# A change to a kernel

A Trainium2 kernel in Tile. Each change is traced through the code before it is run; then its result is given, and at the end why.

## The inputs

From the reference program:

~~~python
D_MODEL = 1024
BATCH = 1
SEQ = 512
DEPTH = 1
CHUNK = 64
MIX_A_WIDTH = D_MODEL // 2
MIX_B_WIDTH = D_MODEL - MIX_A_WIDTH
A_GROUPS = 8
A_GROUP_DIM = MIX_A_WIDTH // A_GROUPS
A_BLOCK = 128
B_HEADS = 8
B_HEAD_DIM = MIX_B_WIDTH // B_HEADS
B_LEFT_CHUNKS = 8
B_BAND = (B_LEFT_CHUNKS + 1) * CHUNK
REL_CLIP = 128
PEER_HEADS = 8
PEER_NKEYS = 128
PEER_EXPERTS = PEER_NKEYS * PEER_NKEYS
PEER_QDIM = 256
PEER_HALF = PEER_QDIM // 2
PEER_TOPK = 16
PEER_TOKEN_BLOCK = 128
IN_COLS = 2 * MIX_A_WIDTH + 3 * MIX_B_WIDTH
EPS = 1e-6
NEG_INF = -1e30
kernel_name = "hybrid_gmlp_chunkattn_peer_block"
_drawn_inputs = setup_inputs
def setup_inputs(seed: int = 0) -> dict:
    key = jax.random.key(seed)
    ks = jax.random.split(key, 16)
    f32 = jnp.float32
    nrm = lambda k, shape, sc: jax.random.normal(k, shape, f32) * sc
    return {
        "x": nrm(ks[0], (BATCH, SEQ, D_MODEL), 1.0),
        "ln_mix_g": 1.0 + nrm(ks[1], (DEPTH, D_MODEL), 0.02),
        "w_in": nrm(ks[2], (DEPTH, D_MODEL, IN_COLS), D_MODEL ** -0.5),
        "gmlp_norm_g": 1.0 + nrm(ks[3], (DEPTH, MIX_A_WIDTH), 0.02),
        "gmlp_w_s": nrm(ks[4], (DEPTH, A_GROUPS, A_BLOCK, A_BLOCK), A_BLOCK ** -0.5),
        "gmlp_b_s": 1.0 + nrm(ks[5], (DEPTH, A_GROUPS, A_BLOCK), 0.1),
        "q_norm_g": 1.0 + nrm(ks[6], (DEPTH, B_HEAD_DIM), 0.02),
        "k_norm_g": 1.0 + nrm(ks[7], (DEPTH, B_HEAD_DIM), 0.02),
        "rel_bias": nrm(ks[8], (DEPTH, B_HEADS, 2 * REL_CLIP + 1), 0.1),
        "w_out": nrm(ks[9], (DEPTH, D_MODEL, D_MODEL), D_MODEL ** -0.5),
        "ln_ffn_g": 1.0 + nrm(ks[10], (DEPTH, D_MODEL), 0.02),
        "peer_w_query": nrm(ks[11], (DEPTH, D_MODEL, PEER_HEADS * PEER_QDIM), D_MODEL ** -0.5),
        "peer_sub_keys": nrm(ks[12], (DEPTH, PEER_HEADS, 2, PEER_NKEYS, PEER_HALF), PEER_HALF ** -0.5),
        "peer_u": nrm(ks[13], (DEPTH, PEER_EXPERTS, D_MODEL), D_MODEL ** -0.5),
        "peer_v": nrm(ks[14], (DEPTH, PEER_EXPERTS, D_MODEL), 0.1),
    }
def setup_inputs(seed=0):
    import zlib
    import numpy as np
    out = dict(_drawn_inputs(seed))
    spreads = {}
    factors = {'ln_mix_g': 3.742,
     'gmlp_norm_g': 23.152,
     'q_norm_g': 8.0,
     'k_norm_g': 8.0,
     'rel_bias': 23.138,
     'ln_ffn_g': 64.0,
     'gmlp_b_s': 3.573}
    for name, (base, spread) in spreads.items():
        noise = np.random.default_rng([zlib.crc32(name.encode()), seed]).standard_normal(out[name].shape)
        drawn = base * np.exp(spread * noise) if base else spread * noise
        out[name] = __import__('jax').numpy.asarray(drawn.astype(out[name].dtype))
    for name, factor in factors.items():
        out[name] = (out[name] * factor).astype(out[name].dtype)
    return out
~~~

## The kernel

This version passes the check below.

~~~python
import itertools
from contextlib import ExitStack
import concourse.bass as bass
import concourse.tile as tile
from concourse import mybir
from concourse.masks import make_identity
F32 = mybir.dt.float32
F32R = mybir.dt.float32r
BF16 = mybir.dt.bfloat16
I32 = mybir.dt.int32
U32 = mybir.dt.uint32
AF = mybir.ActivationFunctionType
ALU = mybir.AluOpType
AX = mybir.AxisListType
PSUM = bass.MemoryType.PSUM
DRAM = bass.MemoryType.DRAM
P = 128
D = 1024
S = 512
TT = S // P
KT = D // P
WA = 512
HB = 8
NH = 8
TOPK = 16
NK = 128
CH = 256
EPS = 1e-6
LOW = -3.0e38
NPAIR = [TOPK // (i + 1) for i in range(TOPK)]
NCAND = sum(NPAIR)
POFF = [sum(NPAIR[:i]) for i in range(TOPK)]
GT = 1
ND = TT - GT
T0 = GT * P
NDT = ND * P
NB = 128
BC = 2
NCHK = NB // BC
RAW, HI, LO, ROW = 3, 5, 5, 4
AHEAD = 20
FILL = 1
SLACK = 4
PRIO = 400
GB = 4
TC = 8
TG = 32
NG = NDT // TG
BH = 32
def bcast_rows(ap, n):
    return bass.AP(tensor=ap.tensor, offset=ap.offset, ap=[[0, P], [1, n]])
def hybrid_block(tc, x, ln1, w_in, gng, wsT, bsb, qkg, bias, w_out, ln2c, ln2, wq, skT, uT, ud, vd, out, dbg=None):
    nc = tc.nc
    dbg = dbg or {}
    ctx = ExitStack()
    with ctx:
        const = ctx.enter_context(tc.tile_pool(name="const", bufs=1))
        wst = ctx.enter_context(tc.tile_pool(name="wst", bufs=2))
        ps_u = ctx.enter_context(tc.tile_pool(name="ps_u", bufs=2, space=PSUM))
        ps_a = ctx.enter_context(tc.tile_pool(name="ps_a", bufs=6, space=PSUM))
        dram = ctx.enter_context(tc.tile_pool(name="dram", bufs=1, space=DRAM))
        def pu():
            return ps_u.tile([P, 512], F32, name="pu", tag="pu")
        def pa():
            return ps_a.tile([P, 512], F32, name="pa", tag="pa")
        def big(tag, dt, bufs):
            return wst.tile([P, 1024], dt, name=tag, tag=tag, bufs=bufs)
        ident = const.tile([P, P], F32, name="ident")
        make_identity(nc, ident)
        iota_k = const.tile([P, P], F32, name="iota_k")
        nc.gpsimd.iota(iota_k, pattern=[[1, P]], base=0, channel_multiplier=0,
                       allow_small_or_imprecise_dtypes=True)
        def load_split(src, **dims):
            raw = big("raw", F32, RAW)
            hi = big("hi", F32R, HI)
            lo = big("lo", F32R, LO)
            fold = (lambda v: v.rearrange("p (a b) -> p a b", **dims)) if dims else (lambda v: v)
            nc.sync.dma_start(fold(raw), src)
            nc.scalar.activation(hi, raw, AF.Copy)
            nc.vector.tensor_tensor(lo, raw, hi.bitcast(F32), op=ALU.subtract)
            return fold(hi), fold(lo)
        def chunk_of(w, c):
            n = 1024 // CH
            parts = [load_split(w[j * n * P:(j + 1) * n * P, c * CH:(c + 1) * CH]
                                .rearrange("(k p) n -> p k n", p=P), b=CH) for j in range(KT // n)]
            def at(k, cols=slice(0, CH)):
                return tuple(v[:, k % n, cols] for v in parts[k // n])
            return at
        def mm3(ps, lh, rh, first, last):
            nc.tensor.matmul(ps, lh[0], rh[0], start=first, stop=False)
            nc.tensor.matmul(ps, lh[0], rh[1], start=False, stop=False)
            nc.tensor.matmul(ps, lh[1], rh[0], start=False, stop=last)
        def rms_scale(pool, ss, n, w):
            r = pool.tile([P, w], F32, name="rstd", tag=f"rstd{w}", bufs=2)
            nc.vector.tensor_scalar(r, ss, 1.0 / n, EPS, op0=ALU.mult, op1=ALU.add)
            nc.scalar.activation(r, r, AF.Sqrt)
            nc.vector.reciprocal(r, r)
            return r
        def norm_transposed(pool, tiles, gcol, hi, lo, junk_pool):
            xs = []
            for t in range(TT):
                ss = junk_pool.tile([P, 1], F32, name="ss", tag="ss", bufs=4)
                junk = junk_pool.tile([P, D], BF16, name="junk", tag="junk", bufs=2)
                nc.scalar.activation(junk, tiles[t], AF.Square, accum_out=ss)
                r = rms_scale(junk_pool, ss, D, 1)
                xt = junk_pool.tile([P, D], F32, name="xs", tag="xs", bufs=4)
                nc.vector.tensor_scalar(xt, tiles[t], r, None, op0=ALU.mult)
                xs.append(xt)
            for k in range(KT):
                ps = pa()
                for t in range(TT):
                    nc.tensor.transpose(ps[:, t * P:(t + 1) * P], xs[t][:, k * P:(k + 1) * P], ident)
                nc.scalar.activation(hi[:, k, :], ps, AF.Copy, scale=gcol[:, k:k + 1])
                nc.vector.scalar_tensor_tensor(lo[:, k, :], ps, gcol[:, k:k + 1], hi[:, k, :].bitcast(F32),
                                               op0=ALU.mult, op1=ALU.subtract)
            return xs
        x_r = x.rearrange("(t p) d -> t p d", p=P)
        out_r = out.rearrange("(t p) d -> t p d", p=P)
        g1c = const.tile([P, KT], F32, name="g1c")
        nc.sync.dma_start(g1c, ln1)
        g2c = const.tile([P, KT], F32, name="g2c")
        nc.sync.dma_start(g2c, ln2c)
        qkgt = const.tile([P, 2], F32, name="qkgt")
        nc.sync.dma_start(qkgt, qkg)
        xm_ctx = ExitStack()
        xm = xm_ctx.enter_context(tc.tile_pool(name="xm", bufs=1))
        xh = xm.tile([P, KT, S], F32R, name="xh")
        xl = xm.tile([P, KT, S], F32R, name="xl")
        mh = xm.tile([P, KT, S], F32R, name="mh")
        ml = xm.tile([P, KT, S], F32R, name="ml")
        pre_ctx = ExitStack()
        pre = pre_ctx.enter_context(tc.tile_pool(name="pre", bufs=1))
        qkT = pre.tile([P, 8, S], F32, name="qkT")
        v_sb = [pre.tile([P, WA], F32, name=f"v_sb{t}") for t in range(TT)]
        vn = [pre.tile([P, WA], F32, name=f"vn{t}") for t in range(TT)]
        ugT = pre.tile([P, 4, S], F32, name="ugT")
        def token_major(col, evac):
            w = chunk_of(w_in, col // CH)
            for t in range(TT):
                ps = pu()
                tok = slice(t * P, (t + 1) * P)
                for k in range(KT):
                    mm3(ps[:, :CH], (xh[:, k, tok], xl[:, k, tok]), w(k), k == 0, k == KT - 1)
                evac(t, ps[:, :CH])
        with tc.tile_pool(name="prea", bufs=1) as prea:
            x_t = []
            for t in range(TT):
                xt = prea.tile([P, D], F32, name="x_t", tag="xq", bufs=4)
                nc.sync.dma_start(xt, x_r[t])
                x_t.append(xt)
            norm_transposed(prea, x_t, g1c, xh, xl, prea)
            qk = [prea.tile([P, D], F32, name="qk", tag="xq", bufs=4) for t in range(TT)]
            for c in range(4):
                token_major(2 * WA + c * CH,
                            lambda t, ps: nc.scalar.copy(qk[t][:, c * CH:(c + 1) * CH], ps))
            for t in range(TT):
                sq = prea.tile([P, D], F32, name="sq", tag="xs", bufs=4)
                nc.scalar.activation(sq, qk[t], AF.Square)
                ss = prea.tile([P, 16], F32, name="ssh", tag="ssh", bufs=2)
                nc.vector.reduce_sum(ss, sq.rearrange("p (h d) -> p h d", d=64), axis=AX.X)
                r = rms_scale(prea, ss, 64, 16)
                qn = prea.tile([P, D], F32, name="qn", tag="xs", bufs=4)
                nc.vector.tensor_tensor(qn.rearrange("p (h d) -> p h d", d=64),
                                        qk[t].rearrange("p (h d) -> p h d", d=64),
                                        r[:, :, None].to_broadcast([P, 16, 64]), op=ALU.mult)
                for half in range(2):
                    ps = pa()
                    for j in range(4):
                        nc.tensor.transpose(ps[:, j * P:(j + 1) * P],
                                            qn[:, (4 * half + j) * P:(4 * half + j + 1) * P], ident)
                    nc.scalar.activation(qkT[:, 4 * half:4 * half + 4, t * P:(t + 1) * P],
                                         ps.rearrange("p (j t) -> p j t", t=P), AF.Copy,
                                         scale=qkgt[:, half:half + 1])
            for c in range(2):
                token_major(4 * WA + c * CH,
                            lambda t, ps: nc.scalar.copy(v_sb[t][:, c * CH:(c + 1) * CH], ps))
        with tc.tile_pool(name="preb", bufs=1) as preb:
            wst_t = preb.tile([P, 8, P], F32, name="wst_t")
            nc.sync.dma_start(wst_t, wsT)
            nc.gpsimd.memset(wst_t[64:128, :, 0:64], 0.0)
            bst = preb.tile([P, 4, P], F32, name="bst")
            nc.sync.dma_start(bst, bsb)
            gngt = preb.tile([P, WA], F32, name="gngt")
            nc.gpsimd.dma_start(gngt, bcast_rows(gng, WA))
            def rows_of(h):
                return slice((h % 2) * 64, (h % 2) * 64 + 64)
            bts, pes, pTs, pvs = {}, {}, {}, {}
            def scores(h, t):
                if t == 0:
                    bt = preb.tile([P, S], F32, name="bt", tag="bt", bufs=2)
                    nc.sync.dma_start(bt, bias[h])
                    nc.gpsimd.memset(bt[0:64, 448:512], -1.0e30)
                    bts[h] = bt
                rows = rows_of(h)
                nk = (t + 1) * P
                ps = pa()
                nc.tensor.matmul(ps[:, :nk], qkT[rows, h // 2, t * P:(t + 1) * P],
                                 qkT[rows, 4 + h // 2, :nk], start=True, stop=True)
                sc = preb.tile([P, S], F32, name="sc", tag="sc", bufs=2)
                nc.vector.scalar_tensor_tensor(sc[:, :nk], ps[:, :nk], 0.125, bts[h][:, S - nk:],
                                               op0=ALU.mult, op1=ALU.add)
                st = preb.tile([P, 4], F32, name="st", tag="st", bufs=4)
                nc.vector.tensor_reduce(st[:, 0:1], sc[:, :nk], axis=AX.X, op=ALU.max, negate=True)
                pe = preb.tile([P, S], F32, name="pe", tag="pe", bufs=3)
                nc.scalar.activation(pe[:, :nk], sc[:, :nk], AF.Exp, bias=st[:, 0:1], accum_out=st[:, 1:2])
                nc.vector.reciprocal(st[:, 2:3], st[:, 1:2])
                nc.vector.tensor_scalar(pe[:, :nk], pe[:, :nk], st[:, 2:3], None, op0=ALU.mult)
                pes[h, t] = pe
            def transposed(h, t):
                pe = pes.pop((h, t))
                nk = (t + 1) * P
                pt = pa()
                for j in range(t + 1):
                    nc.tensor.transpose(pt[:, j * P:(j + 1) * P], pe[:, j * P:(j + 1) * P], ident)
                pT = preb.tile([P, S], F32, name="pT", tag="pT", bufs=2)
                nc.scalar.copy(pT[:, :nk], pt[:, :nk])
                pTs[h, t] = pT
            def values(h, t):
                if h % 2 == 0 and t == 0:
                    pvs[h // 2] = pa()
                pv = pvs[h // 2]
                pT = pTs.pop((h, t))
                for j in range(t + 1):
                    nc.tensor.matmul(pv[rows_of(h), t * P:(t + 1) * P], v_sb[j][:, h * 64:(h + 1) * 64],
                                     pT[:, j * P:(j + 1) * P], start=j == 0, stop=j == t)
                if h % 2 == 1 and t == TT - 1:
                    k = 4 + h // 2
                    nc.scalar.activation(mh[:, k, :], pv, AF.Copy)
                    nc.vector.tensor_tensor(ml[:, k, :], pv, mh[:, k, :].bitcast(F32), op=ALU.subtract)
            def gate_values():
                for c in range(2):
                    w = chunk_of(w_in, (WA + c * CH) // CH)
                    for t in range(TT):
                        ps = pu()
                        tok = slice(t * P, (t + 1) * P)
                        for k in range(KT):
                            mm3(ps[:, :CH], (xh[:, k, tok], xl[:, k, tok]), w(k), k == 0, k == KT - 1)
                        nc.scalar.activation(vn[t][:, c * CH:(c + 1) * CH], ps[:, :CH], AF.Gelu_apprx_tanh)
                        yield
                for t in range(TT):
                    ss = preb.tile([P, 1], F32, name="ss", tag="ss", bufs=4)
                    junk = preb.tile([P, WA], BF16, name="junk", tag="junk", bufs=2)
                    nc.scalar.activation(junk, vn[t], AF.Square, accum_out=ss)
                    r = rms_scale(preb, ss, WA, 1)
                    nc.vector.scalar_tensor_tensor(vn[t], vn[t], r, gngt, op0=ALU.mult, op1=ALU.mult)
            def gated():
                for c in range(2):
                    w = chunk_of(w_in, c)
                    for m in range(2):
                        ps = pu()
                        for k in range(KT):
                            mm3(ps, w(k, slice(m * P, (m + 1) * P)), (xh[:, k, :], xl[:, k, :]),
                                k == 0, k == KT - 1)
                            if k % 4 == 3:
                                yield
                        nc.scalar.activation(ugT[:, 2 * c + m, :], ps, AF.Gelu_apprx_tanh)
            def spatial():
                for t in range(TT):
                    ps = pa()
                    for g in range(8):
                        nc.tensor.matmul(ps[(g % 2) * 64:(g % 2) * 64 + 64, (g // 2) * P:(g // 2 + 1) * P],
                                         vn[t][:, g * 64:(g + 1) * 64], wst_t[:, g, :], start=True, stop=True)
                    a = preb.tile([P, 4, P], F32, name="a", tag="a", bufs=2)
                    nc.vector.tensor_tensor(a, ps.rearrange("p (g i) -> p g i", i=P), bst, op=ALU.add)
                    tok = slice(t * P, (t + 1) * P)
                    nc.vector.tensor_tensor(a, a, ugT[:, :, tok], op=ALU.mult)
                    nc.scalar.activation(mh[:, 0:4, tok], a, AF.Copy)
                    nc.vector.tensor_tensor(ml[:, 0:4, tok], a, mh[:, 0:4, tok].bitcast(F32), op=ALU.subtract)
                    yield
            for _ in itertools.chain(gate_values(), gated()):
                pass
            fill = spatial()
            steps = [(h, t) for h in range(HB) for t in range(TT)]
            for i in range(len(steps) + 3):
                if i < len(steps):
                    scores(*steps[i])
                if 0 <= i - 2 < len(steps):
                    transposed(*steps[i - 2])
                next(fill, None)
                if 0 <= i - 3 < len(steps):
                    values(*steps[i - 3])
            for _ in fill:
                pass
        pre_ctx.close()
        xbp = ctx.enter_context(tc.tile_pool(name="xbp", bufs=1, side="right"))
        xbh = xbp.tile([P, KT, S], F32R, name="xbh")
        xbl = xbp.tile([P, KT, S], F32R, name="xbl")
        x2d = dram.tile([TT, P, D], F32, name="x2d")
        xbd = dram.tile([P, D], F32, name="xbd")
        with tc.tile_pool(name="prec", bufs=1) as preb:
            x2 = []
            for t in range(TT):
                xt = preb.tile([P, D], F32, name="x2", tag="x2", bufs=TT)
                nc.sync.dma_start(xt, x_r[t])
                x2.append(xt)
            for c in range(D // CH):
                w = chunk_of(w_out, c)
                for t in range(TT):
                    ps = pu()
                    tok = slice(t * P, (t + 1) * P)
                    for k in range(KT):
                        mm3(ps[:, :CH], (mh[:, k, tok], ml[:, k, tok]), w(k), k == 0, k == KT - 1)
                    cs = slice(c * CH, (c + 1) * CH)
                    nc.vector.tensor_tensor(x2[t][:, cs], x2[t][:, cs], ps[:, :CH], op=ALU.add)
            for t in range(TT):
                nc.sync.dma_start(x2d[t], x2[t])
            g2row = preb.tile([P, D], F32, name="g2row")
            nc.gpsimd.dma_start(g2row, bcast_rows(ln2, D))
            xs = norm_transposed(preb, x2, g2c, xbh, xbl, preb)
            nc.vector.tensor_tensor(xs[0], xs[0], g2row, op=ALU.mult)
            nc.sync.dma_start(xbd, xs[0])
        xm_ctx.close()
        rt = ctx.enter_context(tc.tile_pool(name="rt", bufs=1))
        eidx = rt.tile([P, TT, NH * TOPK], F32, name="eidx")
        gate = rt.tile([P, TT, NH * TOPK], F32, name="gate")
        eint = rt.tile([P, NH * TOPK], I32, name="eint")
        hw = rt.tile([P, NH * TOPK], F32, name="hw")
        actp = ctx.enter_context(tc.tile_pool(name="actp", bufs=1, side="right"))
        acts = {}
        def first_product(c):
            act = actp.tile([P, BC, NDT], F32, name="act", tag="act", bufs=AHEAD + 1)
            for b in range(BC):
                hi, lo = load_split(uT[c * BC + b], b=P)
                ps = pu()
                for k in range(KT):
                    mm3(ps[:, :NDT], (hi[:, k, :], lo[:, k, :]),
                        (xbh[:, k, T0:], xbl[:, k, T0:]), k == 0, k == KT - 1)
                nc.scalar.activation(act[:, b, :], ps[:, :NDT], AF.Gelu_apprx_tanh)
            acts[c] = act
        routing = ExitStack()
        rq = routing.enter_context(tc.tile_pool(name="rq", bufs=1))
        bits = rq.tile([P, 6], U32, name="bits")
        for i in range(6):
            nc.vector.memset(bits[:, i:i + 1], 1 << i)
        def top16(val, pos, src, scratch):
            nc.vector.max(val[:, 0:8], src)
            nc.vector.max_index(pos[:, 0:8], val[:, 0:8], src)
            nc.vector.match_replace(scratch, val[:, 0:8], src, LOW)
            nc.vector.max(val[:, 8:16], scratch)
            nc.vector.max_index(pos[:, 8:16], val[:, 8:16], scratch)
        for h in range(NH):
            w = chunk_of(wq, h)
            skt = rq.tile([P, 2, NK], F32, name="skt", tag="skt", bufs=2)
            nc.sync.dma_start(skt, skT[:, 2 * h:2 * h + 2, :])
            top = rq.tile([P, 2, TT, 2, TOPK], F32, name="top", tag="top", bufs=2)
            pos = rq.tile([P, TT, 2, TOPK], U32, name="pos", tag="pos", bufs=2)
            for p2 in range(2):
                ps = pa()
                for k in range(KT):
                    mm3(ps, w(k, slice(p2 * P, (p2 + 1) * P)), (xbh[:, k, :], xbl[:, k, :]),
                        k == 0, k == KT - 1)
                qt = rq.tile([P, S], F32, name="qt", tag="qt", bufs=2)
                nc.scalar.copy(qt, ps)
                sp = pa()
                for t in range(TT):
                    nc.tensor.matmul(sp[:, t * P:(t + 1) * P], qt[:, t * P:(t + 1) * P],
                                     skt[:, p2, :], start=True, stop=True)
                sc = rq.tile([P, TT, NK], F32, name="scr", tag="scr", bufs=2)
                nc.scalar.copy(sc, sp.rearrange("p (t n) -> p t n", n=NK))
                for t in range(TT):
                    rep = rq.tile([P, NK], F32, name="rep", tag="rep", bufs=2)
                    top16(top[:, 0, t, p2, :], pos[:, t, p2, :], sc[:, t, :], rep)
            nc.vector.tensor_scalar(top[:, 1, :, 0, :], pos[:, :, 0, :], float(NK), None, op0=ALU.mult)
            nc.vector.tensor_copy(top[:, 1, :, 1, :], pos[:, :, 1, :])
            cand = rq.tile([P, 2, TT, NCAND], F32, name="cand", tag="cand", bufs=2)
            a = top.rearrange("p a t q r -> p (a t) q r")
            c = cand.rearrange("p a t n -> p (a t) n")
            for i in range(8):
                n = NPAIR[i]
                nc.vector.tensor_tensor(c[:, :, POFF[i]:POFF[i] + n], a[:, :, 1, 0:n],
                                        a[:, :, 0, i:i + 1].to_broadcast([P, 2 * TT, n]), op=ALU.add)
            nc.vector.tensor_tensor(c[:, :, POFF[8]:NCAND], a[:, :, 0, 8:16],
                                    a[:, :, 1, 0:1].to_broadcast([P, 2 * TT, 8]), op=ALU.add)
            best = rq.tile([P, TT, TOPK], F32, name="best", tag="best", bufs=2)
            bpos = rq.tile([P, TT, TOPK], U32, name="bpos", tag="bpos", bufs=2)
            for t in range(TT):
                rep = rq.tile([P, NCAND], F32, name="rep2", tag="rep2", bufs=2)
                top16(best[:, t, :], bpos[:, t, :], cand[:, 0, t, :], rep)
            mask = rq.tile([P, 6, TT * TOPK], U32, name="mask", tag="mask", bufs=1)
            nc.vector.tensor_tensor(mask, bpos.rearrange("p t k -> p (t k)")[:, None, :]
                                    .to_broadcast([P, 6, TT * TOPK]),
                                    bits[:, :, None].to_broadcast([P, 6, TT * TOPK]), op=ALU.bitwise_and)
            mask = mask.rearrange("p l (t k) -> p l t k", k=TOPK)
            tree = rq.tile([P, TT, TOPK, 32], F32, name="tree", tag="tree", bufs=1)
            nc.scalar.copy(tree, cand[:, 1, :, None, 0:32].to_broadcast([P, TT, TOPK, 32]))
            for i in reversed(range(6)):
                if i == 5:
                    n = NCAND - 32
                    other = cand[:, 1, :, None, 32:NCAND].to_broadcast([P, TT, TOPK, n])
                else:
                    n = 1 << i
                    other = tree[:, :, :, n:2 * n]
                nc.vector.copy_predicated(tree[:, :, :, 0:n],
                                          mask[:, i, :, :, None].to_broadcast([P, TT, TOPK, n]), other)
            hs = slice(h * TOPK, (h + 1) * TOPK)
            nc.vector.tensor_copy(eidx[:, :, hs], tree[:, :, :, 0])
            ex = rq.tile([P, TT, TOPK], F32, name="ex", tag="ex", bufs=2)
            nc.vector.tensor_tensor(ex, best, best[:, :, 0:1].to_broadcast([P, TT, TOPK]), op=ALU.subtract)
            nc.scalar.activation(ex, ex, AF.Exp)
            zs = rq.tile([P, TT], F32, name="zs", tag="zs", bufs=2)
            nc.vector.reduce_sum(zs, ex, axis=AX.X)
            nc.vector.reciprocal(zs, zs)
            nc.vector.tensor_tensor(gate[:, :, hs], ex, zs[:, :, None].to_broadcast([P, TT, TOPK]),
                                    op=ALU.mult)
            for _ in range(FILL):
                first_product(len(acts))
        nc.vector.tensor_copy(eint, eidx[:, 0, :])
        routing.close()
        if "eidx" in dbg:
            nc.sync.dma_start(dbg["eidx"], eidx)
            nc.sync.dma_start(dbg["gate"], gate)
        gd = dram.tile([NB // GB, P, NG, GB * TG], F32, name="gd")
        gp_ctx = ExitStack()
        gp = gp_ctx.enter_context(tc.tile_pool(name="gp", bufs=1))
        def gates_of(t):
            ei = gp.tile([P, NH * TOPK], I32, name="ei", tag="ei", bufs=1)
            ii = gp.tile([P, 2, NH * TOPK], I32, name="ii", tag="ii", bufs=1)
            ff = gp.tile([P, 2, NH * TOPK], F32, name="ff", tag="ff", bufs=1)
            nc.vector.tensor_copy(ei, eidx[:, t, :])
            nc.vector.tensor_scalar(ii[:, 0, :], ei, 7, None, op0=ALU.logical_shift_right)
            nc.vector.tensor_scalar(ii[:, 1, :], ei, NK - 1, None, op0=ALU.bitwise_and)
            nc.vector.tensor_copy(ff, ii)
            ps = pa()
            nc.tensor.transpose(ps[:, 0:P], ff[:, 0, :], ident)
            nc.tensor.transpose(ps[:, P:2 * P], ff[:, 1, :], ident)
            nc.tensor.transpose(ps[:, 2 * P:3 * P], gate[:, t, :], ident)
            it = ps[:, 0:2 * P].rearrange("p (a t) -> p a t", a=2)
            gt = gp.tile([P, P], F32, name="gt", tag="gt", bufs=2)
            nc.scalar.copy(gt, ps[:, 2 * P:3 * P])
            return it, gt
        def gate_chunk(t, c, g, sts):
            it, gt = g
            ts_ = slice(c * TC, (c + 1) * TC)
            full = [P, TC, P]
            am = gp.tile([P, TC, P], F32, name="am", tag="am", bufs=2)
            bm = gp.tile([P, TC, P], F32, name="bm", tag="bm", bufs=2)
            io = iota_k[:, None, :].to_broadcast(full)
            nc.vector.tensor_tensor(bm, io, it[:, 1, ts_, None].to_broadcast(full), op=ALU.is_equal)
            nc.gpsimd.tensor_tensor(bm, bm, gt[:, ts_, None].to_broadcast(full), op=ALU.mult)
            nc.vector.tensor_tensor(am, io, it[:, 0, ts_, None].to_broadcast(full), op=ALU.is_equal)
            for q in range(TC // 4):
                ps = pa()
                for i in range(4):
                    nc.tensor.matmul(ps[:, i * P:(i + 1) * P], am[:, 4 * q + i, :], bm[:, 4 * q + i, :],
                                     start=True, stop=True)
                pv = ps.rearrange("p (t b) -> p b t", b=NB)
                t0 = (c * TC + 4 * q) % TG
                for x, st in enumerate(sts):
                    nc.scalar.copy(st[:, :, t0:t0 + 4], pv[:, x * BH:(x + 1) * BH, :])
        done = 0
        for t in range(GT, TT):
            g = gates_of(t)
            for n in range(P // TG):
                sts = [gp.tile([P, BH, TG], F32, name="gst", tag="gst", bufs=5) for _ in range(NB // BH)]
                for c in range(TG // TC):
                    gate_chunk(t, n * (TG // TC) + c, g, sts)
                    done += 1
                    while len(acts) < min(AHEAD, NH * FILL + (AHEAD - NH * FILL) * done // (ND * P // TC)):
                        first_product(len(acts))
                for x, st in enumerate(sts):
                    qs = slice(x * BH // GB, (x + 1) * BH // GB)
                    nc.sync.dma_start(gd[qs, :, (t - GT) * (P // TG) + n, :].rearrange("q p f -> p q f"),
                                      st.rearrange("p (q b) t -> p q (b t)", b=GB))
        gp_ctx.close()
        ep = ctx.enter_context(tc.tile_pool(name="ep", bufs=1))
        xb0 = ep.tile([P, D], F32, name="xb0")
        nc.sync.dma_start(xb0, xbd)
        acc0 = ep.tile([P, D], F32, name="acc0")
        nc.sync.dma_start(acc0, x2d[0])
        def gather_u(j):
            row = ep.tile([P, D], F32, name="row", tag="row", bufs=ROW)
            nc.gpsimd.indirect_dma_start(out=row, out_offset=None, in_=ud,
                                         in_offset=bass.IndirectOffsetOnAxis(ap=eint[:, j:j + 1], axis=0))
            nc.vector.scalar_tensor_tensor(row, row, 1.0, xb0, op0=ALU.mult, op1=ALU.mult,
                                           accum_out=hw[:, j:j + 1])
            if j % TOPK == TOPK - 1:
                hs = slice(j + 1 - TOPK, j + 1)
                nc.scalar.activation(hw[:, hs], hw[:, hs], AF.Gelu_apprx_tanh)
                nc.vector.tensor_tensor(hw[:, hs], hw[:, hs], gate[:, 0, hs], op=ALU.mult)
        def gather_v(j):
            row = ep.tile([P, D], F32, name="row", tag="row", bufs=ROW)
            nc.gpsimd.indirect_dma_start(out=row, out_offset=None, in_=vd,
                                         in_offset=bass.IndirectOffsetOnAxis(ap=eint[:, j:j + 1], axis=0))
            nc.vector.scalar_tensor_tensor(acc0, row, hw[:, j:j + 1], acc0, op0=ALU.mult, op1=ALU.add)
        gathers = []
        for h in range(NH + 1):
            for j in range(TOPK):
                if h < NH:
                    gathers.append((gather_u, h * TOPK + j))
                if h > 0:
                    gathers.append((gather_v, (h - 1) * TOPK + j))
        def gather_some(n):
            for _ in range(min(n, len(gathers))):
                f, j = gathers.pop(0)
                f(j)
        accs = [[pa() for _ in range(2)] for _ in range(ND)]
        gcs = {}
        def second_product(c):
            if (c * BC) % GB == 0:
                gc = ep.tile([P, NG, GB, TG], F32, name="gc", tag="gc", bufs=2)
                nc.sync.dma_start(gc.rearrange("p n b t -> p (n b t)"),
                                  gd[c * BC // GB].rearrange("p n f -> p (n f)"))
                gcs[0] = gc
            gc = gcs[0]
            w = [load_split(vd.rearrange("(a b) d -> a b d", b=NB)[:, c * BC + b, :]) for b in range(BC)]
            act = acts.pop(c)
            wh = ep.tile([P, BC, NDT], F32R, name="wh", tag="wh", bufs=2)
            wl = ep.tile([P, BC, NDT], F32R, name="wl", tag="wl", bufs=2)
            for b in range(BC):
                bb = (c * BC + b) % GB
                av = act[:, b, :].rearrange("p (n t) -> p n t", t=TG)
                nc.vector.tensor_tensor(av, av, gc[:, :, bb, :], op=ALU.mult)
            nc.scalar.activation(wh, act, AF.Copy)
            mark = nc.vector.tensor_tensor(wl, act, wh.bitcast(F32), op=ALU.subtract)
            for b in range(BC):
                first = c == 0 and b == 0
                last = c == NCHK - 1 and b == BC - 1
                for t in range(ND):
                    tok = slice(t * P, (t + 1) * P)
                    for half in range(2):
                        ds_ = slice(half * 512, (half + 1) * 512)
                        nc.tensor.matmul(accs[t][half], wh[:, b, tok], w[b][0][:, ds_], start=first, stop=False)
                        nc.tensor.matmul(accs[t][half], wh[:, b, tok], w[b][1][:, ds_], start=False, stop=False)
                    for half in range(2):
                        ds_ = slice(half * 512, (half + 1) * 512)
                        nc.tensor.matmul(accs[t][half], wl[:, b, tok], w[b][0][:, ds_], start=False, stop=last)
            return mark
        total = len(gathers)
        weight = 2 * NCHK - AHEAD
        with tc.manual_schedule(engines={mybir.EngineType.PE}):
            for c in range(NCHK):
                with tc.high_priority(offset=PRIO):
                    mark = second_product(c)
                    if c + AHEAD < NCHK:
                        first_product(c + AHEAD)
                passed = c + 1 + min(c + 1, NCHK - AHEAD)
                with tc.issue_after(mark.ins if hasattr(mark, "ins") else mark):
                    gather_some(min(total, total * passed // (weight - SLACK)) - (total - len(gathers)))
            gather_some(len(gathers))
        nc.sync.dma_start(out_r[0], acc0)
        for t in range(ND):
            res = ep.tile([P, D], F32, name="res", tag="row", bufs=ROW)
            nc.sync.dma_start(res, x2d[GT + t])
            for half in range(2):
                ds_ = slice(half * 512, (half + 1) * 512)
                nc.vector.tensor_tensor(res[:, ds_], res[:, ds_], accs[t][half], op=ALU.add)
            nc.sync.dma_start(out_r[GT + t], res)
def layouts(inputs):
    import numpy as np
    f = {k: np.asarray(v) for k, v in inputs.items()}
    diff = np.arange(P)[:, None] + 384 - np.arange(S)[None, :]
    rel = np.clip(diff, -128, 128) + 128
    a = {
        "x": f["x"][0],
        "ln1": f["ln_mix_g"][0].reshape(KT, P).T,
        "w_in": f["w_in"][0],
        "gng": f["gmlp_norm_g"][0],
        "wsT": f["gmlp_w_s"][0].transpose(2, 0, 1),
        "bsb": np.broadcast_to(f["gmlp_b_s"][0].reshape(4, 2, 1, P), (4, 2, 64, P)).transpose(1, 2, 0, 3)
        .reshape(P, 4, P),
        "qkg": np.stack([np.tile(f["q_norm_g"][0], 2), np.tile(f["k_norm_g"][0], 2)], axis=1),
        "bias": f["rel_bias"][0][:, rel],
        "w_out": f["w_out"][0],
        "ln2c": f["ln_ffn_g"][0].reshape(KT, P).T,
        "ln2": f["ln_ffn_g"][0],
        "wq": f["peer_w_query"][0],
        "skT": f["peer_sub_keys"][0].transpose(3, 0, 1, 2).reshape(P, 2 * NH, NK),
        "uT": f["peer_u"][0].reshape(P, NB, KT, P).transpose(1, 3, 2, 0).reshape(NB, P, KT * P),
        "ud": f["peer_u"][0],
        "vd": f["peer_v"][0],
    }
    return {k: np.ascontiguousarray(v) for k, v in a.items()}
def kernel(**inputs):
    import concourse.bacc as bacc
    from concourse.bass_utils import run_bass_kernel_spmd
    nc = bacc.Bacc("TRN2", target_bir_lowering=False, num_devices=1)
    arrays, args = {}, []
    for name, a in layouts(inputs).items():
        arrays[f"in_{name}"] = a
        args.append(nc.dram_tensor(f"in_{name}", a.shape, mybir.dt.from_np(a.dtype), kind="ExternalInput").ap())
    args.append(nc.dram_tensor("out_0", (S, D), F32, kind="ExternalOutput").ap())
    with tile.TileContext(nc) as tc:
        hybrid_block(tc, *args)
    r = run_bass_kernel_spmd(nc, [arrays], core_ids=[0])
    return r.results[0]["out_0"].reshape(1, S, D)
~~~

## The check

Each version is built for the chip and then run in the instruction-level simulator with its race detector on. The run must end, and the outputs must be finite and agree with the reference within bounds. A version can fail by a data race, a semaphore race, a deadlock, NaN or inf, wrong values, a read of memory that it has not written, or a refusal by the build. The simulator fills memory that was never written with NaN and refuses most reads of bytes that still belong to an earlier tile. Tile gives a tile its slot at its first write; tiles of one tag take their slots in the order in which the code first writes them, while other ready work may be reordered; a deadlock over slots is found when the kernel is built. The race detector takes semaphore waits and drains, with what follows from them, as order. Queue order serves between TensorE's matmuls and transposes, except in the row-tile case below; on another engine it does not order a compute instruction's write after an earlier compute instruction's read, whatever the distance. It also counts as data races, when nothing orders them, two engines on one PSUM bank and 32-partition quadrant, reads included; two matmuls from different row tiles of one tiling mode into one bank and quadrant; and two Pool instructions in which different Q7 cores both read or both write the same 16 partitions, the cores being counted from each operand's start partition. A wait on an engine's compute instruction covers its earlier compute instructions. Most reads of SBUF or PSUM bytes last written under another tensor's name are refused, padding included.

## Change 1, to the kernel above

~~~diff
--- before.py
+++ after.py
@@ -37,8 +37,10 @@
 NB = 128
 BC = 2
 NCHK = NB // BC
+LAG = 3
 RAW, HI, LO, ROW = 3, 5, 5, 4
 AHEAD = 20
+LAST = 1
 FILL = 1
 SLACK = 4
 PRIO = 400
@@ -49,7 +51,7 @@
 BH = 32
 def bcast_rows(ap, n):
     return bass.AP(tensor=ap.tensor, offset=ap.offset, ap=[[0, P], [1, n]])
-def hybrid_block(tc, x, ln1, w_in, gng, wsT, bsb, qkg, bias, w_out, ln2c, ln2, wq, skT, uT, ud, vd, out, dbg=None):
+def hybrid_block(tc, x, ln1, w_in, gng, wsT, bsb, qkg, bias, w_out, ln2, wq, skT, uT, ud, vd, out, dbg=None):
     nc = tc.nc
     dbg = dbg or {}
     ctx = ExitStack()
@@ -96,30 +98,28 @@
             nc.scalar.activation(r, r, AF.Sqrt)
             nc.vector.reciprocal(r, r)
             return r
-        def norm_transposed(pool, tiles, gcol, hi, lo, junk_pool):
+        def norm_transposed(pool, tiles, gain, hi, lo):
             xs = []
             for t in range(TT):
-                ss = junk_pool.tile([P, 1], F32, name="ss", tag="ss", bufs=4)
-                junk = junk_pool.tile([P, D], BF16, name="junk", tag="junk", bufs=2)
+                ss = pool.tile([P, 1], F32, name="ss", tag="ss", bufs=4)
+                junk = pool.tile([P, D], BF16, name="junk", tag="junk", bufs=2)
                 nc.scalar.activation(junk, tiles[t], AF.Square, accum_out=ss)
-                r = rms_scale(junk_pool, ss, D, 1)
-                xt = junk_pool.tile([P, D], F32, name="xs", tag="xs", bufs=4)
-                nc.vector.tensor_scalar(xt, tiles[t], r, None, op0=ALU.mult)
+                r = rms_scale(pool, ss, D, 1)
+                xt = pool.tile([P, D], F32, name="xs", tag="xs", bufs=4)
+                nc.vector.scalar_tensor_tensor(xt, tiles[t], r, gain, op0=ALU.mult, op1=ALU.mult)
                 xs.append(xt)
-            for k in range(KT):
-                ps = pa()
-                for t in range(TT):
-                    nc.tensor.transpose(ps[:, t * P:(t + 1) * P], xs[t][:, k * P:(k + 1) * P], ident)
-                nc.scalar.activation(hi[:, k, :], ps, AF.Copy, scale=gcol[:, k:k + 1])
-                nc.vector.scalar_tensor_tensor(lo[:, k, :], ps, gcol[:, k:k + 1], hi[:, k, :].bitcast(F32),
-                                               op0=ALU.mult, op1=ALU.subtract)
+                for j in range(2):
+                    ps = pa()
+                    for k in range(4):
+                        nc.tensor.transpose(ps[:, k * P:(k + 1) * P], xt[:, (4 * j + k) * P:(4 * j + k + 1) * P],
+                                            ident)
+                    to = (slice(None), slice(4 * j, 4 * j + 4), slice(t * P, (t + 1) * P))
+                    pv = ps.rearrange("p (k t) -> p k t", t=P)
+                    nc.scalar.copy(hi[to], pv)
+                    nc.vector.tensor_tensor(lo[to], pv, hi[to].bitcast(F32), op=ALU.subtract)
             return xs
         x_r = x.rearrange("(t p) d -> t p d", p=P)
         out_r = out.rearrange("(t p) d -> t p d", p=P)
-        g1c = const.tile([P, KT], F32, name="g1c")
-        nc.sync.dma_start(g1c, ln1)
-        g2c = const.tile([P, KT], F32, name="g2c")
-        nc.sync.dma_start(g2c, ln2c)
         qkgt = const.tile([P, 2], F32, name="qkgt")
         nc.sync.dma_start(qkgt, qkg)
         xm_ctx = ExitStack()
@@ -148,7 +148,9 @@
                 xt = prea.tile([P, D], F32, name="x_t", tag="xq", bufs=4)
                 nc.sync.dma_start(xt, x_r[t])
                 x_t.append(xt)
-            norm_transposed(prea, x_t, g1c, xh, xl, prea)
+            g1 = prea.tile([P, D], F32, name="g1")
+            nc.gpsimd.dma_start(g1, bcast_rows(ln1, D))
+            norm_transposed(prea, x_t, g1, xh, xl)
             qk = [prea.tile([P, D], F32, name="qk", tag="xq", bufs=4) for t in range(TT)]
             for c in range(4):
                 token_major(2 * WA + c * CH,
@@ -199,9 +201,9 @@
                 sc = preb.tile([P, S], F32, name="sc", tag="sc", bufs=2)
                 nc.vector.scalar_tensor_tensor(sc[:, :nk], ps[:, :nk], 0.125, bts[h][:, S - nk:],
                                                op0=ALU.mult, op1=ALU.add)
-                st = preb.tile([P, 4], F32, name="st", tag="st", bufs=4)
+                st = preb.tile([P, 4], F32, name="st", tag="st", bufs=6)
                 nc.vector.tensor_reduce(st[:, 0:1], sc[:, :nk], axis=AX.X, op=ALU.max, negate=True)
-                pe = preb.tile([P, S], F32, name="pe", tag="pe", bufs=3)
+                pe = preb.tile([P, S], F32, name="pe", tag="pe", bufs=LAG + 1)
                 nc.scalar.activation(pe[:, :nk], sc[:, :nk], AF.Exp, bias=st[:, 0:1], accum_out=st[:, 1:2])
                 nc.vector.reciprocal(st[:, 2:3], st[:, 1:2])
                 nc.vector.tensor_scalar(pe[:, :nk], pe[:, :nk], st[:, 2:3], None, op0=ALU.mult)
@@ -212,7 +214,7 @@
                 pt = pa()
                 for j in range(t + 1):
                     nc.tensor.transpose(pt[:, j * P:(j + 1) * P], pe[:, j * P:(j + 1) * P], ident)
-                pT = preb.tile([P, S], F32, name="pT", tag="pT", bufs=2)
+                pT = preb.tile([P, S], F32, name="pT", tag="pT", bufs=3)
                 nc.scalar.copy(pT[:, :nk], pt[:, :nk])
                 pTs[h, t] = pT
             def values(h, t):
@@ -271,14 +273,14 @@
                 pass
             fill = spatial()
             steps = [(h, t) for h in range(HB) for t in range(TT)]
-            for i in range(len(steps) + 3):
+            for i in range(len(steps) + LAG + 2):
                 if i < len(steps):
                     scores(*steps[i])
-                if 0 <= i - 2 < len(steps):
-                    transposed(*steps[i - 2])
+                if 0 <= i - LAG < len(steps):
+                    transposed(*steps[i - LAG])
                 next(fill, None)
-                if 0 <= i - 3 < len(steps):
-                    values(*steps[i - 3])
+                if 0 <= i - LAG - 2 < len(steps):
+                    values(*steps[i - LAG - 2])
             for _ in fill:
                 pass
         pre_ctx.close()
@@ -288,6 +290,8 @@
         x2d = dram.tile([TT, P, D], F32, name="x2d")
         xbd = dram.tile([P, D], F32, name="xbd")
         with tc.tile_pool(name="prec", bufs=1) as preb:
+            g2row = preb.tile([P, D], F32, name="g2row")
+            nc.gpsimd.dma_start(g2row, bcast_rows(ln2, D))
             x2 = []
             for t in range(TT):
                 xt = preb.tile([P, D], F32, name="x2", tag="x2", bufs=TT)
@@ -304,10 +308,7 @@
                     nc.vector.tensor_tensor(x2[t][:, cs], x2[t][:, cs], ps[:, :CH], op=ALU.add)
             for t in range(TT):
                 nc.sync.dma_start(x2d[t], x2[t])
-            g2row = preb.tile([P, D], F32, name="g2row")
-            nc.gpsimd.dma_start(g2row, bcast_rows(ln2, D))
-            xs = norm_transposed(preb, x2, g2c, xbh, xbl, preb)
-            nc.vector.tensor_tensor(xs[0], xs[0], g2row, op=ALU.mult)
+            xs = norm_transposed(preb, x2, g2row, xbh, xbl)
             nc.sync.dma_start(xbd, xs[0])
         xm_ctx.close()
         rt = ctx.enter_context(tc.tile_pool(name="rt", bufs=1))
@@ -318,7 +319,11 @@
         actp = ctx.enter_context(tc.tile_pool(name="actp", bufs=1, side="right"))
         acts = {}
         def first_product(c):
+            for _ in first_products(c):
+                pass
+        def first_products(c):
             act = actp.tile([P, BC, NDT], F32, name="act", tag="act", bufs=AHEAD + 1)
+            acts[c] = act
             for b in range(BC):
                 hi, lo = load_split(uT[c * BC + b], b=P)
                 ps = pu()
@@ -326,7 +331,7 @@
                     mm3(ps[:, :NDT], (hi[:, k, :], lo[:, k, :]),
                         (xbh[:, k, T0:], xbl[:, k, T0:]), k == 0, k == KT - 1)
                 nc.scalar.activation(act[:, b, :], ps[:, :NDT], AF.Gelu_apprx_tanh)
-            acts[c] = act
+                yield
         routing = ExitStack()
         rq = routing.enter_context(tc.tile_pool(name="rq", bufs=1))
         bits = rq.tile([P, 6], U32, name="bits")
@@ -344,6 +349,7 @@
             nc.sync.dma_start(skt, skT[:, 2 * h:2 * h + 2, :])
             top = rq.tile([P, 2, TT, 2, TOPK], F32, name="top", tag="top", bufs=2)
             pos = rq.tile([P, TT, 2, TOPK], U32, name="pos", tag="pos", bufs=2)
+            qts = []
             for p2 in range(2):
                 ps = pa()
                 for k in range(KT):
@@ -351,15 +357,21 @@
                         k == 0, k == KT - 1)
                 qt = rq.tile([P, S], F32, name="qt", tag="qt", bufs=2)
                 nc.scalar.copy(qt, ps)
+                qts.append(qt)
+            fill = itertools.chain(*[first_products(len(acts) + i) for i in range(FILL)])
+            for p2 in range(2):
                 sp = pa()
                 for t in range(TT):
-                    nc.tensor.matmul(sp[:, t * P:(t + 1) * P], qt[:, t * P:(t + 1) * P],
+                    nc.tensor.matmul(sp[:, t * P:(t + 1) * P], qts[p2][:, t * P:(t + 1) * P],
                                      skt[:, p2, :], start=True, stop=True)
                 sc = rq.tile([P, TT, NK], F32, name="scr", tag="scr", bufs=2)
                 nc.scalar.copy(sc, sp.rearrange("p (t n) -> p t n", n=NK))
+                next(fill, None)
                 for t in range(TT):
                     rep = rq.tile([P, NK], F32, name="rep", tag="rep", bufs=2)
                     top16(top[:, 0, t, p2, :], pos[:, t, p2, :], sc[:, t, :], rep)
+            for _ in fill:
+                pass
             nc.vector.tensor_scalar(top[:, 1, :, 0, :], pos[:, :, 0, :], float(NK), None, op0=ALU.mult)
             nc.vector.tensor_copy(top[:, 1, :, 1, :], pos[:, :, 1, :])
             cand = rq.tile([P, 2, TT, NCAND], F32, name="cand", tag="cand", bufs=2)
@@ -402,8 +414,6 @@
             nc.vector.reciprocal(zs, zs)
             nc.vector.tensor_tensor(gate[:, :, hs], ex, zs[:, :, None].to_broadcast([P, TT, TOPK]),
                                     op=ALU.mult)
-            for _ in range(FILL):
-                first_product(len(acts))
         nc.vector.tensor_copy(eint, eidx[:, 0, :])
         routing.close()
         if "eidx" in dbg:
@@ -432,12 +442,13 @@
             it, gt = g
             ts_ = slice(c * TC, (c + 1) * TC)
             full = [P, TC, P]
-            am = gp.tile([P, TC, P], F32, name="am", tag="am", bufs=2)
-            bm = gp.tile([P, TC, P], F32, name="bm", tag="bm", bufs=2)
+            am = gp.tile([P, TC, P], F32, name="am", tag="am", bufs=3)
+            bm = gp.tile([P, TC, P], F32, name="bm", tag="bm", bufs=3)
             io = iota_k[:, None, :].to_broadcast(full)
             nc.vector.tensor_tensor(bm, io, it[:, 1, ts_, None].to_broadcast(full), op=ALU.is_equal)
             nc.gpsimd.tensor_tensor(bm, bm, gt[:, ts_, None].to_broadcast(full), op=ALU.mult)
             nc.vector.tensor_tensor(am, io, it[:, 0, ts_, None].to_broadcast(full), op=ALU.is_equal)
+            yield
             for q in range(TC // 4):
                 ps = pa()
                 for i in range(4):
@@ -447,20 +458,34 @@
                 t0 = (c * TC + 4 * q) % TG
                 for x, st in enumerate(sts):
                     nc.scalar.copy(st[:, :, t0:t0 + 4], pv[:, x * BH:(x + 1) * BH, :])
-        done = 0
-        for t in range(GT, TT):
-            g = gates_of(t)
-            for n in range(P // TG):
-                sts = [gp.tile([P, BH, TG], F32, name="gst", tag="gst", bufs=5) for _ in range(NB // BH)]
-                for c in range(TG // TC):
-                    gate_chunk(t, n * (TG // TC) + c, g, sts)
-                    done += 1
-                    while len(acts) < min(AHEAD, NH * FILL + (AHEAD - NH * FILL) * done // (ND * P // TC)):
-                        first_product(len(acts))
-                for x, st in enumerate(sts):
-                    qs = slice(x * BH // GB, (x + 1) * BH // GB)
-                    nc.sync.dma_start(gd[qs, :, (t - GT) * (P // TG) + n, :].rearrange("q p f -> p q f"),
-                                      st.rearrange("p (q b) t -> p q (b t)", b=GB))
+        def gate_chunks():
+            for t in range(GT, TT):
+                g = gates_of(t)
+                for n in range(P // TG):
+                    sts = [gp.tile([P, BH, TG], F32, name="gst", tag="gst", bufs=6) for _ in range(NB // BH)]
+                    for c in range(TG // TC):
+                        yield gate_chunk(t, n * (TG // TC) + c, g, sts)
+                    yield store(t, n, sts)
+        def store(t, n, sts):
+            for x, st in enumerate(sts):
+                qs = slice(x * BH // GB, (x + 1) * BH // GB)
+                nc.sync.dma_start(gd[qs, :, (t - GT) * (P // TG) + n, :].rearrange("q p f -> p q f"),
+                                  st.rearrange("p (q b) t -> p q (b t)", b=GB))
+            yield
+        done, before = 0, []
+        for g in gate_chunks():
+            next(g, None)
+            before.append(g)
+            if len(before) > 1:
+                for _ in before.pop(0):
+                    pass
+            done += 1
+            while len(acts) < min(AHEAD - LAST, NH * FILL + (AHEAD - NH * FILL) * done // (NG * (TG // TC + 1))):
+                first_product(len(acts))
+        for _ in before.pop(0):
+            pass
+        while len(acts) < AHEAD:
+            first_product(len(acts))
         gp_ctx.close()
         ep = ctx.enter_context(tc.tile_pool(name="ep", bufs=1))
         xb0 = ep.tile([P, D], F32, name="xb0")
@@ -552,7 +577,7 @@
     rel = np.clip(diff, -128, 128) + 128
     a = {
         "x": f["x"][0],
-        "ln1": f["ln_mix_g"][0].reshape(KT, P).T,
+        "ln1": f["ln_mix_g"][0],
         "w_in": f["w_in"][0],
         "gng": f["gmlp_norm_g"][0],
         "wsT": f["gmlp_w_s"][0].transpose(2, 0, 1),
@@ -561,7 +586,6 @@
         "qkg": np.stack([np.tile(f["q_norm_g"][0], 2), np.tile(f["k_norm_g"][0], 2)], axis=1),
         "bias": f["rel_bias"][0][:, rel],
         "w_out": f["w_out"][0],
-        "ln2c": f["ln_ffn_g"][0].reshape(KT, P).T,
         "ln2": f["ln_ffn_g"][0],
         "wq": f["peer_w_query"][0],
         "skT": f["peer_sub_keys"][0].transpose(3, 0, 1, 2).reshape(P, 2 * NH, NK),
~~~

### Trace

**Step 1. The hunks in order.**
- Constants: `LAG = 3` and `LAST = 1` are added.
- Signature: `ln2c` goes.
- `norm_transposed`: takes a row gain, applies it before the transposes, and fills `hi`/`lo` four k-blocks at a time per token tile. `g1c`/`g2c` go.
- `prea`: new `g1` [128,1024], loaded by a broadcast DMA.
- Attention: `st` 6 bufs, `pe` `LAG + 1` = 4, `pT` 3; stage offsets become 3 and 5.
- `prec`: `g2row` is loaded early; the later multiply of `xs[0]` goes.
- `first_products` becomes a generator, with `acts[c]` set at its start.
- Routing: both `qt` come first, then score matmuls interleaved with the fill.
- Gates: `am`/`bm` 3 bufs, `gst` 6; `gate_chunk` becomes a generator; `gate_chunks`, `store` and a driving loop are new.
- `layouts`: `ln1` flat, `ln2c` gone.

**Step 2. Arguments and gains.** The dictionary order is now x, ln1, w_in, gng, wsT, bsb, qkg, bias, w_out, ln2, wq, skT, uT, ud, vd, and the signature lists the same sequence, then `out`. `bcast_rows(ln1, D)` reads 1024 elements with partition step 0 from a flat array, so every partition of `g1` gets the row before `scalar_tensor_tensor(xt, tiles[t], r, gain, ...)` reads it.

**Step 3. `norm_transposed` coverage.** For t=0, j=0 the transposes fill `ps[:, 0:512]` from `xt` columns 0..511, and `to` is k 0..3, tokens 0..127. For t=3, j=1 it is k 4..7, tokens 384..511. All 8×512 entries of `hi` and `lo` are written. Could ScalarE and VectorE collide in the bank? The VectorE subtract reads `hi[to]`, which ScalarE writes from that bank, so the data dependence orders them. `xs[0]` already holds x·r·gain, so dropping the later multiply leaves the same `xbd`; four `xs` buffers hold four tiles.

**Step 4. Attention pipeline.** At i=5: `scores` step 5, `transposed` step 2, `values` step 0. Live `pe`: steps 2..5, four, and there are four slots. Live `pT`: steps 0, 1, 2, three in three. At the last trip i = 32+3+2−1 = 36, `values` takes step 31. `pv` for a head pair is first written at `values` (h even, t=0) and read at (h odd, t=3), eight steps later; the other `pa` tiles are consumed in passing, so six slots suffice. No cycle appears.

**Step 5. Routing.** `qts` holds two `qt` tiles in two slots; the next head's first `qt` waits only for matmuls already written. With `FILL` 1, `len(acts) + 0` is evaluated when the list is built, so head h gets chunk h. The two `next(fill, None)` calls issue b=0 and b=1, and the final loop exhausts the generator. After eight heads `acts` has 8 entries.

**Step 6. Space in the gate phase, in bytes per partition.**
- const 512+512+32 = 1056
- wst 13×4096 = 53248
- xbp 32768
- rt 5120
- actp 21×3072 = 64512
- Subtotal 156704
- gp: ei 512, ii 1024, ff 1024, gt 1024, am 12288, bm 12288, gst 24576 = 52736

The total is 209440. The Trainium skill's SBUF page gives about 208 KiB usable on trn2 after the descriptor scratch, that is 212992. About 3.5 KB is left, so it fits on that figure. For `prea`: 1056 + 53248 + 65536 + 40960 + roughly 41.5 KB comes to about 202 KB, also under.

**Step 7. The gate generators, first group (t=1, n=0).** `TG // TC` = 4, so `gate_chunks` yields chunks 0, 1, 2, 3, then `store(1, 0, sts)`. The driver does `next(g, None)`, appends, and if `len(before) > 1` exhausts the oldest.
- Trip 1: the first half of chunk 0 (bm, gate multiply, am) up to `yield`. `before` = [0].
- Trip 2: the first half of chunk 1; chunk 0 finishes, writing `st[:, :, 0:4]` and `4:8`.
- Trip 3: the first half of chunk 2; chunk 1 finishes, writing 8..15.
- Trip 4: the first half of chunk 3; chunk 2 finishes, writing 16..23. `before` = [3].
- Trip 5: g is `store`.

What does `next` run inside `store`? Its body is `for x, st in enumerate(sts): ... nc.sync.dma_start(...)`, and the `yield` stands after the loop, not before it. So `next` writes all four DMAs at once. Only afterwards does `before.pop(0)` exhaust chunk 3, whose second half does `t0 = (c * TC + 4 * q) % TG` = 24 and 28 and writes `st[:, :, 24:32]`.

**Step 8. Does anything put those writes before the DMAs?** The DMA source is `st.rearrange("p (q b) t -> p q (b t)", b=GB)`, the whole [32 × 32] tile including t 24..31. Tile derives dependences from the order in which the code touches a tile: the copies into 24..31 come after the DMA in that order, so they are write-after-read and wait for the DMA. The scheduler cannot turn that round. The DMA therefore reads 8 of every 32 columns before any instruction writes them under this `gst` tile.

What lies there? In the first group each `gst` tile has a fresh slot. Its bytes were either never written, hence NaN, or last written under another tensor's name, for example a routing tile of the closed `rq` pool. Both are refused or unwritten reads. In later groups the slot holds an earlier `gst` tile's columns, which is again another tile's data.

**Step 9. Later groups and the end.** Group n=1 repeats the pattern: trip 6 starts chunk 4 and exhausts `store`, which has nothing left to do. All 12 groups store without their last chunk. The final `before.pop(0)` exhausts the last `store`; its chunk 15 finished in the trip before, again after the DMAs. So the fault is systematic.

**Step 10. Could a build deadlock come earlier?** `gst` has six slots and four tiles per group. Group 1's tiles are first written in the trip after its chunk 1 starts, when group 0's four are fully accessed and releasable. `am`/`bm` have at most two chunks in flight in three slots. `gates_of(t+1)` runs after chunk 15 of t has finished, so `it`'s bank is releasable and five other `pa` slots serve the matmuls. With `acts`, 8 + 12·done//60 is capped at 19, then filled to 20, in 21 slots. No cycle is seen.

**Step 11. Weighing.** Arguments, norm, attention, routing and space close. The one certain fault is that `store` issues its DMAs on the first `next`, one trip before the last chunk's second half fills columns 24..31. It holds on every schedule, since the trace order fixes the dependence. The first of those DMAs should be met as a read of unwritten or foreign bytes, before any NaN or wrong gate reaches `second_product`. The forecast is a failure on that read.

Verdict before the run: it reads memory that it has not written, or goes out of bounds (chance of passing: 3 in 100).

### Result

The version read memory that it had not written, or went out of bounds.

~~~text
RuntimeError: Attempt to read data for sbuf tensor gst_4710 (id: 647) accessed memory that's potentially conflicting with
  - pos_4200 (line 351, 
~~~

## Trying a fix

Steps 7 and 8 found this fault: `gst_4710` is a `gst` tile read by `store` ahead of the last chunk's writes, and `pos_4200` (line 351) is the old routing tile whose bytes it met. The message is cut there. The `yield` must precede the DMAs.

~~~diff
--- before.py
+++ after.py
@@ -468,9 +468,9 @@
                     yield store(t, n, sts)
         def store(t, n, sts):
+            yield
             for x, st in enumerate(sts):
                 qs = slice(x * BH // GB, (x + 1) * BH // GB)
                 nc.sync.dma_start(gd[qs, :, (t - GT) * (P // TG) + n, :].rearrange("q p f -> p q f"),
                                   st.rearrange("p (q b) t -> p q (b t)", b=GB))
-            yield
         done, before = 0, []
         for g in gate_chunks():
~~~

The first `next` on `store` now issues nothing, so chunk 3 fills columns 24..31 before the DMAs. In the next trip `store` is exhausted, still before chunk 4 writes the next four `gst` tiles in six slots, so no slot cycle arises. The last `before.pop(0)` issues the final DMAs. No tile is added. What remains is a second fault in the later phases, which the failed run may have hidden. Chance of passing: 92 in 100.

The patched version passed the check.

The run confirms the moved `yield`: the version passes, though it was not run on a chip. The patch cures the fault, since every `store` now follows its group's last chunk. It gives up only the issue of a group's DMAs one trip earlier, where they could not stand; the rest of the change stays. The change's other hunks passed together, none tested alone.

## Why change 1 failed

The rule that decides the case is the stated one: most reads of bytes last written under another tensor's name are refused, and this DMA's read is one of them. Tile keeps the order in which the code makes conflicting accesses to a tile, so a copy issued after the DMA into columns that the DMA reads can only wait for it. Before the change, `gate_chunk` was a plain call that finished before the DMA loop. By the code, a chip would store stale bytes as a quarter of the gates in `gd`, and `second_product` would multiply by them (not run).

The trace in hindsight. The forecast was right; step 7 decided it, by running the driver until `store` met its first `next`, and step 8 fixed the dependence and even guessed a routing tile as the old owner. Step 10 is false in "first written in the trip after its chunk 1 starts": group 1's chunk 1 starts on trip 7, and that same trip exhausts its chunk 0, which makes the first writes. Step 8 overreaches in "In later groups the slot holds an earlier `gst` tile's columns": with six slots and four tiles a group, two slots are likely still fresh when group 1 begins. Step 11 is false in "one trip before the last chunk's second half fills columns 24..31": by step 7 both happen on trip 5, the DMAs first and the second half after them. Step 4 miscounts in "eight steps later": from (h even, t=0) to (h odd, t=3) is seven steps, which changes nothing there. The patched version settles the space doubt of step 6, since it allocates the same tiles, and it builds without a deadlock although its DMAs go out a trip later than step 10 assumed.

To carry over. When straight-line code becomes generators that a driver advances one step ahead, check on which side of its first `yield` each consumer's reads stand, and run the driver up to the first consumer to see whether the last producer has finished.
